# A change to a kernel

A Trainium2 kernel in Tile. Each change is traced through the code before it is run; then its result is given, and at the end why.

## The inputs

From the reference program:

~~~python
D_MODEL = 1024
BATCH = 1
SEQ = 1024
DEPTH = 1
HEAD_DIM = 64
ATTN_GROUPS = ((128, 1), (512, 4), (2048, 16))
N_GROUPS = len(ATTN_GROUPS)
ATTN_HEADS_PER_GROUP = 4
ATTN_GROUP_WIDTH = ATTN_HEADS_PER_GROUP * HEAD_DIM
Q_BLOCK = 128
ROPE_THETA = 10000.0
RWKV_HEADS = 8
RWKV_WIDTH = RWKV_HEADS * HEAD_DIM
DECAY_LORA = 32
ICLR_LORA = 32
GATE_LORA = 96
RWKV_GN_EPS = 64e-5
D_FF = 4 * D_MODEL
PLE_DIM = 256
NORM_EPS = 1e-6
ATTN_QKV_COLS = 3 * N_GROUPS * ATTN_GROUP_WIDTH
RWKV_SPLITS = (RWKV_WIDTH, 2 * RWKV_WIDTH, 3 * RWKV_WIDTH,
               3 * RWKV_WIDTH + DECAY_LORA, 3 * RWKV_WIDTH + DECAY_LORA + ICLR_LORA)
RWKV_COLS = 3 * RWKV_WIDTH + DECAY_LORA + ICLR_LORA + GATE_LORA
GATE_COLS = 2 * D_MODEL
IN_COLS = ATTN_QKV_COLS + RWKV_COLS + GATE_COLS
kernel_name = 'hybrid_dilated_attn_rwkv7_gated_block'
~~~

The reference program's inputs, by name, type and shape:

~~~text
x: float32 [1, 1024, 1024]
p: float32 [1, 1, 1024, 256]
mix_pre_norm: float32 [1, 1024]
w_in: float32 [1, 1024, 6048]
rwkv_mu: float32 [1, 1696]
rwkv_w0: float32 [1, 512]
rwkv_w2: float32 [1, 32, 512]
rwkv_a0: float32 [1, 512]
rwkv_a2: float32 [1, 32, 512]
rwkv_g2: float32 [1, 96, 512]
rwkv_k_k: float32 [1, 512]
rwkv_k_a: float32 [1, 512]
rwkv_r_k: float32 [1, 8, 64]
rwkv_ln_w: float32 [1, 512]
rwkv_ln_b: float32 [1, 512]
w_attn_up: float32 [1, 256, 1024]
w_rwkv_up: float32 [1, 512, 1024]
w_out: float32 [1, 1024, 1024]
mix_post_norm: float32 [1, 1024]
ffn_pre_norm: float32 [1, 1024]
w_ff_in: float32 [1, 1024, 4096]
w_ff_out: float32 [1, 4096, 1024]
ffn_post_norm: float32 [1, 1024]
w_ple: float32 [1, 256, 1024]
w_ple_gate: float32 [1, 1024, 1024]
ple_post_norm: float32 [1, 1024]
~~~

## The kernel

This version passes the check below. Parts that the changes do not touch are left out, as marked.

~~~python
import math
from contextlib import ExitStack
import numpy as np
import concourse.bass as bass
import concourse.tile as tile
from concourse import mybir
from concourse._compat import with_exitstack
F32 = mybir.dt.float32
F32R = mybir.dt.float32r
AF = mybir.ActivationFunctionType
OP = mybir.AluOpType
AX = mybir.AxisListType
PSUM = bass.MemoryType.PSUM
DRAM = bass.MemoryType.DRAM
D = 1024
T = 1024
KT = D // 128
HD = 64
DILS = (1, 4, 16)
CH = 64
NCH = T // CH
RW = 512
NU = RW // 128
FF = 4096
EPS = 1e-6
GN_EPS = 64e-5
DECAY = math.exp(-0.5)
SCALE = HD ** -0.5
NEG = -1e30
MM = 0.2135
TABLE = {AF.Exp: 0, AF.Sqrt: 1, AF.Sigmoid: 2, AF.Tanh: 2}
C_ID, C_MASK, C_BLK, C_RST, C_EPS, C_GN = 0, 128, 256, 384, 448, 449
N_CS0 = 450
C_BAND, C_BD, C_SEL = N_CS0, N_CS0 + 256, N_CS0 + 384
N_CST = C_SEL + 768
P_MUR, P_MUK, P_MUV, P_MUX, P_W0, P_A0, P_KK, P_KA, P_RK, P_LW, P_LB = (
    0, 4, 8, 12, 14, 18, 22, 26, 30, 34, 38)
N_PRM = 42
class Engine:
    def __init__(self, eng, order, fixed, per):
        self.eng, self.order, self.fixed, self.per = eng, order, fixed, per
        self.end, self.table = 0.0, None
    def __getattr__(self, name):
        f = getattr(self.eng, name)
        def call(*a, **kw):
            n = max(math.prod(x.shape[1:]) for x in a if hasattr(x, "shape"))
            o = self.order
            us = self.fixed + n * self.per
            if name == "activation" and a[2] in TABLE and self.table != TABLE[a[2]]:
                us += 1.3
                self.table = TABLE[a[2]]
            self.end = max(self.end, o.t) + us
            o.dep = max(self.end, o.dep + us, o.t + 0.2 + us)
            return f(*a, **kw)
        return call
class Order:
    def __init__(self):
        self.t = self.dep = 0.0
        self.chains = []
        self.dense = []
        self.cur = self.nxt = None
        self.busy = {}
    def spawn(self, gen, prio=1, after=0.0):
        self.chains.append([self.t + after, prio, gen])
        self.chains.sort(key=lambda c: c[1])
    def add(self, body, load=None, gate=None, late=False):
        self.dense.append((gate, load, body, late))
    def pick(self):
        for i, (gate, load, body, late) in enumerate(self.dense):
            if gate() if gate else i == 0:
                del self.dense[i]
                return body(*load()) if load else body(), late
        return None
    def ahead(self):
        if self.nxt is None:
            self.nxt = self.pick()
    def fill(self):
        if self.cur is None:
            self.cur, self.nxt = self.nxt or self.pick(), None
            if self.cur is None:
                return False
            if not self.cur[1]:
                self.ahead()
        try:
            self.dep = self.t
            d = next(self.cur[0])
        except StopIteration:
            self.cur = None
            return self.fill()
        self.t += d
        self.dep = self.t
        return d > 0
    def run(self):
        while self.chains or self.cur or self.dense or self.nxt:
            for c in self.chains:
                if c[0] <= self.t:
                    try:
                        self.dep = self.t
                        d = next(c[2])
                        c[0] = self.dep + 0.2 if d is None else self.t + d
                    except StopIteration:
                        self.chains.remove(c)
                    break
            else:
                if not self.fill():
                    self.t = max(self.t + 0.1, min((c[0] for c in self.chains), default=0.0))
                    assert self.t < 1e4
    def until(self, t):
        return max(t - self.t, 0.0) + 0.3
    def free(self, *tags):
        while any(self.busy.get(g, 0.0) > self.t for g in tags):
            yield max(min(self.busy.get(g, 0.0) for g in tags) - self.t, 0.05)
    def first(self, tags):
        return min(tags, key=lambda g: self.busy.get(g, 0.0))
    def hold(self, tag):
        self.busy[tag] = self.dep + 0.2
@with_exitstack
def layer(ctx: ExitStack, tc: tile.TileContext, x, pT, wz, wup, w_out, wff1, w_ff2, w_ple, w_pleg,
          lora, prm, gains, cst, rope, out):
    nc = tc.nc
    PE, SY = nc.tensor, nc.sync
    sch = Order()
    V = Engine(nc.vector, sch, 0.07, 0.00104)
    S = Engine(nc.scalar, sch, 0.18, 0.0007)
    G = Engine(nc.gpsimd, sch, 0.08, 0.0022)
    ctx.enter_context(tc.manual_schedule(engines={mybir.EngineType.PE}))
    const = ctx.enter_context(tc.tile_pool(name="const", bufs=1))
    small = ctx.enter_context(tc.tile_pool(name="small", bufs=4))
    wpool = ctx.enter_context(tc.tile_pool(name="w", bufs=2))
    dram = ctx.enter_context(tc.tile_pool(name="dram", bufs=1, space=DRAM))
    o_scr = [dram.tile([128, T], F32, name=f"oscr{w}") for w in range(NU)]
    g_scr = [dram.tile([128, T], F32, name=f"gscr{j}") for j in range(16)]
    h_scr = [dram.tile([128, D], F32, name=f"hscr{i}") for i in range(8)]
    sa_scr = [dram.tile([128, T], F32, name=f"sascr{w}") for w in range(2 * NU)]
    bv_scr = [dram.tile([128, T], F32, name=f"bvscr{w}") for w in range(NU)]
    og_scr = [dram.tile([128, T], F32, name=f"ogscr{w}") for w in range(NU)]
    done = set()
    def mm(out_, a, b, us, start=True, stop=True):
        PE.matmul(out_, a, b, start=start, stop=stop)
        sch.t += us
        sch.dep = sch.t
    def tr(out_, a, us, idn=None):
        PE.transpose(out_, a, ident if idn is None else idn)
        sch.t += us
        sch.dep = sch.t
    def mm3(ps, pairs):
        n = len(pairs)
        for i, (ah, al, bh, bl) in enumerate(pairs):
            PE.matmul(ps, ah, bh, start=i == 0, stop=False)
            yield MM
            PE.matmul(ps, ah, bl, start=False, stop=False)
            yield MM
            PE.matmul(ps, al, bh, start=False, stop=i == n - 1)
            yield MM
    def now(gen):
        for us in gen:
            sch.t += us
            sch.dep = sch.t
    def wait(cond):
        while not cond():
            yield 0.3
    def chain_bank(shape, name, tags=("m0", "m1")):
        tag = sch.first(tags)
        yield from sch.free(tag)
        return psum.tile(shape, F32, name=name, tag=tag), tag
    def wload(src, n=1024):
        raw = wpool.tile([128, 1024], F32, name="wr")
        SY.dma_start(raw[:, :n], src)
        hi = wpool.tile([128, 1024], F32R, name="wh")
        S.activation(hi[:, :n], raw[:, :n], AF.Copy)
        lo = wpool.tile([128, 1024], F32R, name="wl")
        G.tensor_tensor(lo[:, :n], raw[:, :n], hi[:, :n], OP.subtract)
        return hi, lo
    def rstd_of(ss, name):
        r = small.tile([128, 1], F32, name=name)
        S.activation(r, ss, AF.Sqrt, bias=eps, scale=1.0 / D)
        V.reciprocal(r, r)
        return r
    psum = ctx.enter_context(tc.tile_pool(name="ps", bufs=1, space=PSUM))
    ust = ExitStack()
    upool = ust.enter_context(tc.tile_pool(name="u", bufs=1, side="right"))
    uT = [[upool.tile([128, KT, 512], F32R, name=f"u{p}{h}") for h in range(2)] for p in "hl"]
    def zbank():
        return psum.tile([128, 512], F32, name="z", tag="z", bufs=3)
    def zhalf(ps, hi, lo, h):
        yield from mm3(ps, [(hi[:, k * 128:k * 128 + 128], lo[:, k * 128:k * 128 + 128],
                             uT[0][h][:, k, :], uT[1][h][:, k, :]) for k in range(KT)])
    edges = const.tile([128, 2], F32, name="edges")
    zl = [[], []]
    with tc.tile_pool(name="xin", bufs=1) as xp:
        xts = [xp.tile([128, D], F32, name=f"xt{i}") for i in range(8)]
        def load_x(*tiles):
            for i in tiles:
                SY.dma_start(xts[i], x[i * 128:(i + 1) * 128, :])
        g1 = xp.tile([1, D], F32, name="g1")
        SY.dma_start(g1, gains[0:1, :])
        load_x(0)
        cs = const.tile([128, N_CS0], F32, name="cs")
        SY.dma_start(cs, cst[:, 0:N_CS0])
        ident = cs[:, C_ID:C_ID + 128]
        eps = cs[:, C_EPS:C_EPS + 1]
        load_x(1)
        one = xp.tile([1, 128], F32, name="one")
        V.memset(one, 1.0)
        warm = xp.tile([1, 128], F32, name="warm")
        S.activation(warm, one, AF.Sqrt)
        g0 = xp.tile([128, D], F32, name="g0")
        for b, c in enumerate((slice(0, 512), slice(512, 1024))):
            ps = psum.tile([128, 512], F32, name="gb", tag=f"s{b + 2}")
            mm(ps, one, g1[:, c], 0.86)
            S.activation(g0[:, c], ps, AF.Copy)
        tp = [0]
        ub = {}
        def stats(i):
            ss = small.tile([128, 1], F32, name="ss")
            us = xp.tile([128, D], F32, name="us", bufs=4)
            S.activation(us, xts[i], AF.Square, accum_out=ss)
            ub[i] = us, rstd_of(ss, "rs")
        def u_tile(i):
            h, ts = i // 4, slice((i % 4) * 128, (i % 4) * 128 + 128)
            us, r = ub[i]
            V.scalar_tensor_tensor(us, xts[i], r, g0, op0=OP.mult, op1=OP.mult)
            for b in range(2):
                ps = psum.tile([128, 4, 128], F32, name="tp", tag=("m0", "m1", "s1", "s2")[tp[0] % 4])
                tp[0] += 1
                for k in range(4):
                    tr(ps[:, k, :], us[:, (4 * b + k) * 128:(4 * b + k + 1) * 128], 0.11)
                o = (slice(None), slice(4 * b, 4 * b + 4), ts)
                S.activation(uT[0][h][o], ps, AF.Copy)
                V.tensor_tensor(uT[1][h][o], ps, uT[0][h][o], OP.subtract)
        def z_quarter(n, q):
            h, ts = q // 2, slice((q % 2) * 256, (q % 2) * 256 + 256)
            if q % 2 == 0:
                zl[h].append(psum.tile([128, 512], F32, name="z", tag="s3") if h and n else zbank())
            hi, lo = wl[n]
            now(mm3(zl[h][n][:, ts], [(hi[:, k * 128:k * 128 + 128], lo[:, k * 128:k * 128 + 128],
                                       uT[0][h][:, k, ts], uT[1][h][:, k, ts]) for k in range(KT)]))
        stats(0)
        stats(1)
        u_tile(0)
        wl = [wload(wz[0])]
        load_x(2)
        u_tile(1)
        stats(2)
        wl.append(wload(wz[1]))
        load_x(3, 4, 5, 6, 7)
        pr = const.tile([128, N_PRM], F32, name="pr")
        SY.dma_start(pr, prm)
        omu = const.tile([128, 14], F32, name="omu")
        V.tensor_scalar(omu, pr[:, 0:14], -1.0, 1.0, op0=OP.mult, op1=OP.add)
        oka = const.tile([128, NU], F32, name="oka")
        V.tensor_scalar(oka, pr[:, P_KA:P_KA + NU], -1.0, 1.0, op0=OP.mult, op1=OP.add)
        for q in range(4):
            for n in range(2):
                i = 2 * q + 2 + n
                z_quarter(n, q)
                if i < 7:
                    stats(i + 1)
                if i < 8:
                    u_tile(i)
    rt = ctx.enter_context(tc.tile_pool(name="rt", bufs=1, reuse_waits="tile"))
    TAGN = {"BT": 2048, "TM0": 4096, "TM1": 4096, "AR0": 2048, "AR1": 2048, "BK": 2048, "UV": 2048,
            "v": 1024, "r": 1024, "k": 1024, "Ep": 1024, "En": 1024, "a": 1024, "kk": 1024,
            "px": 1024, "pg": 512, "ex": 512, "py": 512, "gst": 512}
    BUFS = {"gst": 2}
    def rtile(shape, name, tag, dt=F32):
        n = 1
        for d in shape[1:]:
            n *= d
        assert n <= TAGN[tag], (shape, tag)
        return rt.tile(shape, dt, name=name, tag=tag, bufs=BUFS.get(tag, 1))
    def shift_half(dst, ps, h, mu, om, edge):
        lo, hi = h * 512, h * 512 + 512
        S.activation(dst[:, lo:hi], ps, AF.Copy, scale=om)
        if h == 0:
            V.tensor_copy(edge, ps[:, 511:512])
        else:
            V.scalar_tensor_tensor(dst[:, lo:lo + 1], edge, mu, dst[:, lo:lo + 1], op0=OP.mult, op1=OP.add)
        V.scalar_tensor_tensor(dst[:, lo + 1:hi], ps[:, 0:511], mu, dst[:, lo + 1:hi],
                               op0=OP.mult, op1=OP.add)
    def add_z(wi, evac, gate=None):
        def body(hi, lo):
            for h in range(2):
                ps = zbank()
                yield from zhalf(ps, hi, lo, h)
                evac(h, ps)
        sch.add(body, lambda: wload(wz[wi]), gate)
    def add_gate(j):
        def evac(h, ps):
            st = rtile([128, 512], "gst", "gst")
            S.activation(st, ps, AF.Copy)
            SY.dma_start(g_scr[j][:, h * 512:(h + 1) * 512], st)
        add_z(32 + j, evac, lambda: True)
    wst = rtile([128, RW], "wst", "py")
    SY.dma_start(wst, lora[0:128])
    wsh = rtile([128, RW], "wsh", "ex", F32R)
    V.tensor_copy(wsh, wst)
    V.tensor_tensor(wsh[64:96], wst[64:96], wsh[64:96], OP.subtract)
    a2l = rtile([128, RW], "a2l", "pg", F32R)
    V.tensor_tensor(a2l[96:128], wst[96:128], wsh[96:128], OP.subtract)
    g2 = rtile([128, RW], "g2", "BK")
    g2r = rtile([128, 2, RW], "g2r", "UV", F32R)
    SY.dma_start(g2[0:96], lora[128:224])
    V.tensor_copy(g2r[0:96, 0], g2[0:96])
    V.tensor_tensor(g2r[0:96, 1], g2[0:96], g2r[0:96, 0], OP.subtract)
    xw = rtile([128, T], "xw", "px")
    xg = rtile([128, T], "xg", "Ep")
    for h in range(2):
        for n, t in ((0, xw), (1, xg)):
            ps = zl[h][n]
            c = slice(P_MUX + n, P_MUX + n + 1)
            shift_half(t, ps, h, pr[:, c], omu[:, c], edges[:, n:n + 1])
    xwh = rtile([128, T], "xwh", "AR1", F32R)
    xgr = rtile([128, 2, T], "xgr", "BT", F32R)
    xgh, xgl = xgr[:, 0], xgr[:, 1]
    lst = rtile([128, 8, 512], "lst", "TM1")
    def lora_out():
        S.activation(xw[0:96], xw[0:96], AF.Tanh)
        S.activation(xwh, xw, AF.Copy)
        V.tensor_tensor(xwh[32:64], xw[32:64], xwh[32:64], OP.subtract)
        S.activation(xg[0:96], xg[0:96], AF.Sigmoid)
        S.activation(xgh, xg, AF.Copy)
        V.tensor_tensor(xgl[0:96], xg[0:96], xgh[0:96], OP.subtract)
        V.tensor_tensor(xgh[96:128], xg[96:128], xgh[96:128], OP.subtract)
        yield 8.0
        i = 0
        for w in range(NU):
            sl = slice(w * 128, w * 128 + 128)
            for n in range(3):
                dst = (sa_scr[2 * w], sa_scr[2 * w + 1], og_scr[w])[n]
                for h in range(2):
                    hs = slice(h * 512, h * 512 + 512)
                    ps, tag = yield from chain_bank([128, 512], "lo", ("m0", "m1", "s1", "s2", "s3"))
                    if n == 0:
                        mm(ps, wsh[0:96, sl], xwh[0:96, hs], MM)
                    elif n == 1:
                        mm(ps, wsh[96:128, sl], xwh[96:128, hs], MM, stop=False)
                        mm(ps, wsh[96:128, sl], xgh[96:128, hs], MM, start=False, stop=False)
                        mm(ps, a2l[96:128, sl], xwh[96:128, hs], MM, start=False)
                    else:
                        now(mm3(ps, [(g2r[0:96, 0, sl], g2r[0:96, 1, sl], xgh[0:96, hs], xgl[0:96, hs])]))
                    st = lst[:, i % 8]
                    i += 1
                    if n < 2:
                        bc = (P_W0, P_A0)[n] + w
                        S.activation(st, ps, AF.Sigmoid, bias=pr[:, bc:bc + 1])
                    else:
                        S.activation(st, ps, AF.Copy)
                    sch.hold(tag)
                    SY.dma_start(dst[:, hs], st)
                    if w:
                        yield 1.0
            done.add(("lo", w))
    RKV = {}
    def add_rkv(w):
        RKV[w] = {}
        for n, nm, pc in ((0, "r", P_MUR), (1, "k", P_MUK), (2, "v", P_MUV)):
            def evac(h, ps, nm=nm, pc=pc):
                d = RKV[w]
                if h == 0:
                    d["x" + nm] = rtile([128, T], nm, nm)
                    d["e" + nm] = small.tile([128, 1], F32, name="edge")
                shift_half(d["x" + nm], ps, h, pr[:, pc + w:pc + w + 1], omu[:, pc + w:pc + w + 1],
                           d["e" + nm])
                if h:
                    d[nm] = d["x" + nm]
            add_z(2 + 3 * w + n, evac, lambda nm=nm: w == 0 or (nm, w - 1) in done)
    blk = cs[:, C_BLK:C_BLK + 128]
    mask = cs[:, C_MASK:C_MASK + 128]
    rst = cs[:, C_RST:C_RST + 64]
    def head_sums(src, hs):
        ps, tag = yield from chain_bank([128, 512], "hs")
        mm(ps, blk, src[:, hs], 0.86)
        return ps, tag
    halves = (slice(0, 512), slice(512, 1024))
    SB3 = [const.tile([128, 128], F32, name=f"S{i}") for i in range(2)]
    for t in SB3:
        V.memset(t, 0.0)
    c3 = lambda t: t.rearrange("p (c t) -> p c t", c=NCH)
    U = {}
    def elementwise(w):
        yield from wait(lambda: ("lo", w) in done)
        pc = lambda c: pr[:, c + w:c + w + 1]
        En = rtile([128, T], "En", "En")
        Ep = rtile([128, T], "Ep", "Ep")
        a = rtile([128, T], "a", "a")
        SY.dma_start(En, sa_scr[2 * w])
        SY.dma_start(a, sa_scr[2 * w + 1])
        yield from wait(lambda: "r" in RKV[w] and "k" in RKV[w])
        r, k = RKV[w]["r"], RKV[w]["k"]
        AR = rtile([128, NCH, 128], "AR", f"AR{w % 2}")
        BK = rtile([128, NCH, 128], "BK", "BK")
        kk = rtile([128, T], "kk", "kk")
        S.activation(kk, k, AF.Square, scale=pc(P_KK))
        d0 = sch.dep
        S.activation(BK[:, :, 64:128], c3(a), AF.Identity, scale=pc(P_KA), bias=oka[:, w:w + 1])
        for c in range(NCH):
            V.tensor_tensor_scan(Ep[:, c * 64:c * 64 + 64], rst, En[:, c * 64:c * 64 + 64], 0.0,
                                 op0=OP.mult, op1=OP.add)
        d1 = sch.dep
        yield sch.until(d0)
        ps, tag = yield from chain_bank([128, 512], "hs")
        for i in range(8):
            mm(ps[:, 2 * i:2 * i + 2], kk[:, i * 128:(i + 1) * 128], cs[:, C_BLK:C_BLK + 128:64], 0.215)
        rn = small.tile([128, 16], F32, name="rn", bufs=1)
        V.tensor_scalar(rn, ps[:, 0:16], 1e-24, None, op0=OP.max)
        sch.hold(tag)
        S.activation(rn, rn, AF.Sqrt)
        V.reciprocal(rn, rn)
        for b in range(2):
            S.activation(kk[:, halves[b]].rearrange("p (a c) -> p a c", c=64),
                         rn[:, 8 * b:8 * b + 8, None].to_broadcast([128, 8, 64]), AF.Copy)
        d0 = sch.dep
        V.tensor_tensor(BK[:, :, 64:128], BK[:, :, 64:128], c3(k), OP.mult)
        sch.dep = max(d1, S.end)
        S.activation(En, Ep, AF.Exp, scale=DECAY)
        S.activation(Ep, Ep, AF.Exp, scale=-DECAY)
        d1 = sch.dep
        wc = small.tile([128, NCH], F32, name="wc", bufs=2)
        V.tensor_copy(wc, Ep[:, 63::64])
        G.tensor_tensor(BK[:, :, 0:64], c3(a), c3(En), OP.mult)
        G.tensor_tensor(AR[:, :, 64:128], c3(r), c3(Ep), OP.mult)
        d2 = sch.dep
        yield sch.until(d0)
        for hs in halves:
            ps, tag = yield from chain_bank([128, 512], "bc")
            for i in range(4):
                tr(ps[:, i * 128:(i + 1) * 128], kk[:, hs][:, i * 128:(i + 1) * 128], 0.11)
            V.scalar_tensor_tensor(kk[:, hs], k[:, hs], pc(P_KK), ps, op0=OP.mult, op1=OP.mult)
            sch.hold(tag)
        done.add(("k", w))
        sch.dep = max(sch.dep, d1)
        V.scalar_tensor_tensor(AR[:, :, 1:64], c3(kk)[:, :, 1:64], -1.0, c3(Ep)[:, :, 0:63],
                               op0=OP.mult, op1=OP.mult)
        V.tensor_scalar(AR[:, :, 0], kk[:, 0::64], -1.0, None, op0=OP.mult)
        V.tensor_tensor(BK[:, :, 64:128], BK[:, :, 64:128], c3(En), OP.mult)
        yield None
        V.tensor_tensor(BK[:, :, 0:64], BK[:, :, 0:64], c3(kk), OP.mult)
        TM = rtile([128, 2, NCH, 128], "TM", f"TM{w % 2}")
        yield sch.until(max(sch.dep, d2))
        for g in range(4):
            cg = slice(4 * g, 4 * g + 4)
            for h in range(2):
                hp = slice(64 * h, 64 * h + 64)
                yield from sch.free(f"m{h}")
                ps = psum.tile([128, 4, 128], F32, name="A", tag=f"m{h}")
                for c in range(4):
                    mm(ps[:, c, :], BK[hp, 4 * g + c, :], AR[hp, 4 * g + c, :], 0.215)
                V.tensor_tensor(TM[:, h, cg, :], ps, mask[:, None, :].to_broadcast([128, 4, 128]), OP.mult)
                sch.hold(f"m{h}")
# ... lines 451 to 455 left out
    def bonus(w, r):
        yield from wait(lambda: "v" in RKV[w])
        v = RKV[w]["v"]
        pss = []
        for hs in halves:
            ps, tag = yield from head_sums(r, hs)
            V.tensor_tensor(r[:, hs], ps, v[:, hs], OP.mult)
            sch.hold(tag)
        SY.dma_start(bv_scr[w], r)
        done.add(("r", w))
    def invert(w):
        TA = U[w]["TM"][:, :, :, 0:64].rearrange("p h c t -> p (h c) t")
        Mp = rtile([64, 32, 32], "Mp", "a")
        X = rtile([64, 32, 32], "X", "kk")
# ... lines 470 to 484 left out
        TQ = rtile([64, 32, 32], "TQ", "Ep")
# ... lines 486 to 491 left out
        for b in range(2):
            ps, tag = yield from chain_bank([128, 16, 32], "tq")
            for i in range(16):
                p = 16 * b + i
                mm(ps[32:64, i, :], TA[0:32, p, 32:64], TQ[0:32, p, :], 0.09)
            V.tensor_copy(TQ[32:64, 16 * b:16 * b + 16, :], ps[32:64])
            sch.hold(tag)
        yield None
        for b in range(2):
            ps, tag = yield from chain_bank([128, 16, 32], "tr")
            for i in range(16):
                p = 16 * b + i
                mm(ps[0:32, i, :], TQ[32:64, p, :], TA[32:64, p, 32:64], 0.09)
            V.tensor_copy(TA[0:32, 16 * b:16 * b + 16, 32:64], ps[0:32])
            sch.hold(tag)
        done.add(("T", w))
    def before_scan(w):
# ... lines 509 to 511 left out
        UV = d["UV"] = rtile([128, NCH, 128], "UV", "UV")
        BT = d["BT"] = rtile([128, NCH, 128], "BT", "BT")
# ... lines 514 to 529 left out
    def scan(w):
# ... lines 531 to 535 left out
        for c in range(NCH):
            if c % 4 == 0:
                tag = ("s1", "s3")[(c // 4) % 2]
                yield from sch.free(tag)
                zy = psum.tile([128, 4, 128], F32, name="zy", tag=tag)
            q = zy[:, c % 4, :]
            if c:
                mm(q, AR[:, c, :], St, 0.215, stop=False)
            for h in range(2):
                hv = slice(64 * h, 64 * h + 64)
                mm(q[0:64, hv], TM[64:128, h, c, 0:64], UV[64:128, c, hv], 0.107, start=c == 0 and h == 0,
                   stop=h == 1)
            zs = small.tile([64, 128], F32, name="zs", bufs=2)
            V.tensor_copy(zs, q[0:64])
            d0 = sch.dep
            if 0 < c < NCH - 1:
                sw = small.tile([128, 128], F32, name="sw", bufs=1)
                S.activation(sw, St, AF.Copy, scale=wc[:, c:c + 1])
            yield sch.until(d0)
            u = psum.tile([64, 128], F32, name="uu", tag="s2")
            for h in range(2):
                hv = slice(64 * h, 64 * h + 64)
                mm(u[:, hv], TM[0:64, h, c, 0:64], zs[:, hv], 0.107)
            V.tensor_copy(UV[0:64, c, :], u)
            yield None
            if c < NCH - 1:
                s3 = psum.tile([128, 64], F32, name="s3", tag="s2")
                for h in range(2):
                    hp = slice(64 * h, 64 * h + 64)
                    mm(s3[hp, :], BT[:, c, hp], UV[:, c, hp], 0.107)
            for h in range(2):
                hv = slice(64 * h, 64 * h + 64)
                mm(q[64:128, hv], TM[:, h, c, 64:128], UV[:, c, hv], 0.107, start=c == 0 and h == 0,
                   stop=h == 1)
            if c < NCH - 1:
# ... lines 571 to 585 left out
    def post(w, i, zy, yq):
# ... lines 587 to 593 left out
        mc = small.tile([128, 8], F32, name="mc", bufs=2)
# ... lines 595 to 603 left out
        vc = small.tile([128, 8], F32, name="vc", bufs=2)
# ... lines 605 to 610 left out
        ps, tag = yield from chain_bank([128, 4, 64], "yt")
# ... lines 612 to 620 left out
    def prepare(w):
        yield from elementwise(w)
        yield from invert(w)
    def rwkv():
        yield from prepare(0)
        for w in range(NU):
            yield from wait(lambda: ("T", w) in done)
            yield from before_scan(w)
            if w + 1 < NU:
                sch.spawn(prepare(w + 1), 1)
            yield from scan(w)
    GORD = (2, 1, 0)
    A = {}
    rope_t, MD, NAT = {}, {}, {}
    def attn_ok(n, x):
        if n == 0:
            return ("S", NU - 2) in done and ("T", NU - 1) in done and (x < 2 or ("v", NU - 1) in done)
        if n == 1:
            return ("T", NU - 1) in done and attn_ok(0, x) and (x < 2 or ("vk", 0) in done)
        return ("B", n - 2) in done and (x < 2 or ("vk", n - 1) in done)
    def add_attn(n):
# ... lines 642 to 644 left out
        L = T // d
        base = 14 + (g * 2 + hp) * 3
        A[n] = {}
        def permuted(dst, ps, h):
            S.activation(dst.rearrange("p (r i) -> p i r", r=d)[:, h * (L // 2):(h + 1) * (L // 2), :],
                         ps.rearrange("p (i r) -> p i r", r=d), AF.Copy)
# ... lines 651 to 668 left out
        def v_evac(h, ps):
            if h == 0:
                A[n]["vx"] = rtile([128, T], "v", "v")
            permuted(A[n]["vx"], ps, h)
            if h == 1:
                A[n][2] = A[n]["vx"]
                A[n]["t"] = sch.dep
# ... lines 676 to 678 left out
    def attention():
# ... lines 680 to 683 left out
        def stat(n=4):
            c = col[0]
            col[0] += 8 * n
            return st[:, c:c + 8 * n].rearrange("p (a b) -> p a b", b=n)
        OTA = rtile([128, 2, 2, T], "OTA", "TM0")
        OTB = rtile([128, 2, 2, T], "OTB", "TM1")
        OT = {g: (OTA[:, 0], OTA[:, 1], OTB[:, 0])[i] for i, g in enumerate(GORD)}
        SB = rtile([128, 4, 2, 256], "SB", "BK")
        PB = rtile([128, 4, 4, 128], "PB", "UV")
        vkb = rtile([128, 2, 8, 128], "vkb", "BT")
        def turn(n):
            yield from wait(lambda: 2 in A[n])
            yield sch.until(A[n]["t"])
            for b in range(2):
                ps, tag = yield from chain_bank([128, 4, 128], "av", ("s1", "s2"))
                for i in range(4):
                    tr(ps[:, i, :], A[n][2][:, (4 * b + i) * 128:(4 * b + i + 1) * 128], 0.107)
                S.activation(vkb[:, n % 2, 4 * b:4 * b + 4, :], ps, AF.Copy)
                sch.hold(tag)
            done.add(("vk", n))
# ... lines 704 to 718 left out
    def unit(n, g, hp, o, vk, SB, PB, amask):
        d = DILS[g]
        L = T // d
        q, k = A[n][0], A[n][1]
        band, bdm = amask[:, 0:256], amask[:, 256:384]
        B = {}
        def scores(b0):
            yield from sch.free("m0", "m1")
            sps = [psum.tile([128, 2, 256], F32, name="sc", tag=f"m{h}") for h in range(2)]
            for b in (b0, b0 + 1):
# ... lines 729 to 731 left out
                for h in range(2):
                    hs = slice(64 * h, 64 * h + 64)
                    mm(sps[h][:, b % 2, :w_], q[hs, b * 128:(b + 1) * 128], k[hs, k0:k0 + w_], w_ / 600)
                B[b] = (first, w_, k0)
            for b in (b0, b0 + 1):
# ... lines 737 to 744 left out
                nm = small.tile([128, 2], F32, name="nm")
# ... lines 746 to 751 left out
        for b0 in range(0, 8, 2):
            if b0 < 6:
                yield from scores(b0 + 2)
            for b in (b0, b0 + 1):
# ... lines 756 to 759 left out
                tp = psum.tile([128, 4, 128], F32, name="pt", tag=tag)
# ... lines 761 to 763 left out
                P = PB[:, b % 4]
# ... lines 765 to 770 left out
            for b in (b0, b0 + 1):
                P, nk, k0, t1 = B[b]
                yield sch.until(t1)
                if b % 4 == 0:
                    yield from sch.free("s3")
                    po = psum.tile([128, 4, 128], F32, name="po", tag="s3")
                for h in range(2):
                    hs = slice(64 * h, 64 * h + 64)
                    for j in range(nk):
                        mm(po[hs, b % 4, :], vk[:, k0 // 128 + j, hs], P[:, 2 * h + j, :], 0.215,
                           start=j == 0, stop=j == nk - 1)
            if b % 4 == 3:
# ... lines 783 to 807 left out
        ps, tag = yield from chain_bank([128, 64], "rc")
# ... lines 809 to 814 left out
    def combine(OT, OA, stat):
# ... lines 816 to 851 left out
        for b in range(2):
            hs = halves[b]
            for hp in range(2):
                o = OA[:, hp, hs]
                for g in (2, 1, 0):
                    ps, tag = yield from chain_bank([128, 512], "cb", ("m0", "m1", "s3"))
                    mm(ps, sel[0:64, 2 * g + hp, :], row[:, hs], MM)
                    x_ = OT[g][:, hp, hs]
                    if g == 2:
# ... lines 861 to 871 left out
    E_RN = 3.5
    SC_Z, SC_U, SC_S = 0.6, 0.6, 0.9
    AT_E, AT_P = 2.6, 0.9
# ... lines 875 to 885 left out
    def mgpool():
        if not mg_:
            ust.close()
            mg_["p"] = ctx.enter_context(tc.tile_pool(name="mg", bufs=1, side="right", reuse_waits="tile"))
        return mg_["p"]
    def mtile(p, h, shape, name, dt):
        return mgpool().tile(shape, dt, name=name, tag=f"mt{p}{h}")
# ... lines 893 to 895 left out
    def bank(tags=("s1", "s2", "s3")):
        zi[0] += 1
        return psum.tile([128, 512], F32, name="bk", tag=tags[zi[0] % len(tags)])
    def load_or(w, eng):
        raw = wpool.tile([128, 1024], F32, name="wr")
        SY.dma_start(raw, o_scr[w])
        hl = rtile([128, 2, T], "orw", ("AR0", "AR1", "BK", "UV")[w], F32R)
        S.activation(hl[:, 0], raw, AF.Copy)
        eng.tensor_tensor(hl[:, 1], raw, hl[:, 0], OP.subtract)
        orT[w] = (hl[:, 0], hl[:, 1])
    def merge(j):
        def load():
            hi, lo = wload(wup[j], 768)
            if j % 2 == 0:
                gt = [rtile([128, T], "g", t) for t in ("a", "kk")]
            else:
                gt2 = rtile([128, 2, T], "g", "BT")
                gt = [gt2[:, 0], gt2[:, 1]]
            for n in range(2):
                SY.dma_start(gt[n], g_scr[2 * j + n])
                S.activation(gt[n], gt[n], AF.Sigmoid)
            return hi, lo, gt
        def body(hi, lo, gt):
# ... lines 919 to 925 left out
            for h, hs in enumerate(halves):
                ps = bank(("s1", "s2"))
                yield from mm3(ps, [wk[2 + i] + (orT[i][0][:, hs], orT[i][1][:, hs]) for i in range(NU)])
                V.tensor_tensor(gr[:, hs], gr[:, hs], ps, OP.mult)
            for h, hs in enumerate(halves):
                while ("A", h) not in done or sch.t < OA_t[h]:
                    yield 0.0
                if mT[0][h] is None:
                    for p in range(2):
                        mT[p][h] = mtile("hl"[p], h, [128, KT, 512], f"mt{p}{h}", F32R)
                ps = zbank()
                yield from mm3(ps, [wk[i] + (oh[:, hs], ol[:, hs]) for i, (oh, ol) in enumerate(oaT)])
                V.tensor_tensor(ga[:, hs], ga[:, hs], ps, OP.mult)
# ... lines 939 to 946 left out
    GA, GB = ("TM0", "TM1"), ("AR0", "AR1", "BK", "UV")
    GC = ("BT", "r", "k", "Ep", "En", "a", "kk")
    def pieces(tags, name, dt):
        out_ = []
        for tag in tags:
            n = TAGN[tag] // 1024
            t = rtile([128, n, 1024], name, tag, dt)
            out_ += [t[:, i] for i in range(n)]
        return out_
    class Split:
        def __init__(self, pcs):
            self.p = [k2(t) for t in pcs]
        def __getitem__(self, key):
            _, k, t = key
            return self.p[k // 2][:, k % 2, t]
    def wsplit(raw_src, outs, shape=None, eng=G):
        raw = wpool.tile([128, 1024], F32, name="wr")
        raw = k2(raw) if shape else raw
        SY.dma_start(raw, raw_src)
        for hi, lo, sl in outs:
            S.activation(hi, raw if sl is None else raw[:, sl], AF.Copy)
            eng.tensor_tensor(lo, raw if sl is None else raw[:, sl], hi, OP.subtract)
    def wo_half(c, tags):
        pcs = pieces(tags, f"wo{c}", F32R)
        res = []
        for i in range(4):
            hi, lo = k2(pcs[i]), k2(pcs[4 + i])
            wsplit(w_out[256 * i:256 * i + 256, halves[c]].rearrange("(k p) c -> p k c", p=128),
                   [(hi, lo, None)], 2, V)
            res += [(hi[:, k, :], lo[:, k, :]) for k in range(2)]
        return res
    def tok(i):
        return i // 4, slice((i % 4) * 128, (i % 4) * 128 + 128)
    wo = {}
    y0 = {}
    ss0 = const.tile([128, 8], F32, name="ss0")
    def out_0(i):
        def body():
            h, ts = tok(i)
            if i == 1:
                wo[1] = wo_half(1, GB)
            ps = zbank()
            yield from mm3(ps, [(mT[0][h][:, k, ts], mT[1][h][:, k, ts]) + wo[0][k] for k in range(KT)])
            if i % 2 == 0:
                y0[i // 2] = rtile([128, 2, 512], "y0", ("r", "k", "Ep", "En")[i // 2])
            y = y0[i // 2][:, i % 2]
            V.tensor_copy(y, ps)
            jk = rtile([128, 512], "jk", "gst")
            S.activation(jk, y, AF.Square, accum_out=ss0[:, i:i + 1])
        sch.add(body)
    def out_1(i):
        def body():
            h, ts = tok(i)
            if i == 0:
# ... lines 1001 to 1006 left out
                fT[0][0], fT[1][0] = Split(pc[0:4]), Split(pc[4:8])
            ps = zbank()
            SY.dma_start(gn["x"][i % 2], x[i * 128:(i + 1) * 128, :])
            yield from mm3(ps, [(mT[0][h][:, k, ts], mT[1][h][:, k, ts]) + wo[1][k] for k in range(KT)])
# ... lines 1011 to 1014 left out
    def ss2(srcs, jks):
        sc = small.tile([128, 2], F32, name="sc")
        for c in range(2):
            S.activation(jks[c], srcs[c], AF.Square, accum_out=sc[:, c:c + 1])
        ss = small.tile([128, 1], F32, name="ss")
        V.tensor_tensor(ss, sc[:, 0:1], sc[:, 1:2], OP.add)
        return rstd_of(ss, "rs")
# ... lines 1022 to 1038 left out
    def mixed(i, ps):
# ... lines 1040 to 1046 left out
        ss = small.tile([128, 1], F32, name="ss")
# ... lines 1048 to 1064 left out
    NG = FF // 512
    def ff1_half(ps, hi, lo, h):
        return mm3(ps, [(hi[:, k * 128:(k + 1) * 128], lo[:, k * 128:(k + 1) * 128],
                         fT[0][h][:, k, slice(0, 512)], fT[1][h][:, k, slice(0, 512)]) for k in range(KT)])
    def ff1_evac(ps, j, h):
        if not h1:
            for p in range(2):
                h1.append(mtile("hl"[p], 1, [128, 4, 2, 512], f"h1{p}", F32R))
        f1 = rtile([128, 512], "f1", "gst")
        f2 = rtile([128, 512], "f2", ("ex", "py")[h])
        S.activation(f1, ps, AF.Relu)
        V.tensor_tensor(f2, f1, f1, OP.mult)
        S.activation(h1[0][:, j, h, :], f2, AF.Copy)
        V.tensor_tensor(h1[1][:, j, h, :], f2, h1[0][:, j, h, :], OP.subtract)
    def load_w2(g, k):
        if not w2:
            w2.extend(pieces(GB, "w2", F32R))
        r0 = (4 * g + k) * 128
        wsplit(w_ff2[r0:r0 + 128, :], [(w2[k], w2[4 + k], full)])
    def ff1(g, j):
        def body(hi, lo):
            for h in range(2):
                ps = zbank()
                yield from ff1_half(ps, hi, lo, h)
                ff1_evac(ps, j, h)
            load_w2(g, j)
        sch.add(body, lambda: wload(wff1[4 * g + j]))
    def ff1_first():
        def body(w_a, w_b):
            for h in range(2):
                while sch.t < t_f.get(4 * h + 3, 1e9):
                    yield 0.0
                for j, w in enumerate((w_a, w_b)):
                    if h and j:
                        sch.ahead()
                    ps = zbank()
                    yield from ff1_half(ps, *w, h)
                    ff1_evac(ps, j, h)
            for j in range(2):
                load_w2(0, j)
# ... lines 1105 to 1123 left out
    P = {}
    def last_weights():
        pg = pieces(GA, "wpg", F32R)
        P["wpg"] = [[Split(pg[4 * p:4 * p + 4]), mtile("hl"[p], 0, [128, KT, 512], "wpg", F32R)]
                    for p in range(2)]
        wpg = P["wpg"]
        for k in range(KT):
            wsplit(w_pleg[k * 128:(k + 1) * 128, :],
                   [(wpg[0][c][:, k, slice(0, 512)], wpg[1][c][:, k, slice(0, 512)], halves[c])
                    for c in range(2)])
        P["g3"] = rtile([128, D], "g3", "v")
        SY.dma_start(P["g3"], gains[3:4, :].to_broadcast([128, D]))
    def ple_weights():
        pq = pieces(GB, "pq", F32R)
        P["p"], P["w"] = (pq[0:2], pq[2:4]), (pq[4:6], pq[6:8])
        P["sg"] = mtile("h", 1, [128, 4, D], "sgr", F32)
        P["jk"] = mtile("l", 1, [128, 4, D], "jkr", F32)
        P["g4"] = P["jk"][:, 0]
        SY.dma_start(P["g4"], gains[4:5, :].to_broadcast([128, D]))
        for k in range(2):
            wsplit(pT[k * 128:(k + 1) * 128, :], [(P["p"][0][k], P["p"][1][k], full)])
            wsplit(w_ple[k * 128:(k + 1) * 128, :], [(P["w"][0][k], P["w"][1][k], full)])
    hT = {}
    def finish(i):
# ... lines 1148 to 1156 left out
        hi = wpool.tile([128, KT, 128], F32R, name="wh")
        lo = wpool.tile([128, KT, 128], F32R, name="wl")
        yield from put_T(a, hi, lo, 0)
        hT[i] = (hi, lo, sch.dep + 0.1)
    def gate_mm(i):
        def body():
            if i == 0:
                ple_weights()
            hi, lo, t0 = hT[i]
            wpg = P["wpg"]
            for c in range(2):
                ps = zbank()
                yield from mm3(ps, [(hi[:, k, :], lo[:, k, :], wpg[0][c][:, k, slice(0, 512)],
                                     wpg[1][c][:, k, slice(0, 512)]) for k in range(KT)])
                S.activation(P["sg"][:, i % 4, halves[c]], ps, AF.Sigmoid)
            done.add(("G", i))
        sch.add(body, None, lambda: i in hT and sch.t >= hT[i][2])
    def e_mm(i):
        def body():
            ts = slice(i * 128, i * 128 + 128)
            sg = P["sg"][:, i % 4]
            sc = small.tile([128, 2], F32, name="sc")
# ... lines 1179 to 1185 left out
            ss = small.tile([128, 1], F32, name="ss")
# ... lines 1187 to 1194 left out
    M_LAT, P_LAT = 7.5, 6.0
# ... lines 1196 to 1212 left out
_INS = ["x", "pT", "wz", "wup", "w_out", "wff1", "w_ff2", "w_ple", "w_pleg", "lora", "prm", "gains",
        "cst", "rope"]
def _constants():
# ... lines 1216 to 1238 left out
    for g, d in enumerate(DILS):
        order = np.arange(T).reshape(T // d, d).T.reshape(-1)
        rope[g, 0] = np.tile(cos[:, order], (4, 1))
        rope[g, 1] = np.tile(np.concatenate([-sin[:, order], sin[:, order]]), (2, 1))
    return c, rope
def _tiles(w, cols):
    k, n = w.shape[0] // 128, w.shape[1] // 128
    return np.ascontiguousarray(w.reshape(k, 128, n, 128).transpose(2, 1, 0, 3).reshape(n, 128, k * 128))
def _layout(inp):
    g = {k: np.asarray(v) for k, v in inp.items()}
    w = g["w_in"][0]
    A, R = 3 * 768, 1696
    wa, wr, wg = w[:, :A], w[:, A:A + R], w[:, A + R:]
# ... lines 1252 to 1290 left out
def kernel(**inputs):
# ... lines 1292 to 1297 left out
    for name in _INS:
        a = np.ascontiguousarray(lay[name])
        arrays[f"in_{name}_dram"] = a
        args.append(nc.dram_tensor(f"in_{name}_dram", a.shape, mybir.dt.from_np(a.dtype),
                                   kind="ExternalInput").ap())
    args.append(nc.dram_tensor("out_0_dram", (T, D), F32, kind="ExternalOutput").ap())
# ... lines 1304 to 1308 left out
~~~

## The check

Each version is built for the chip and then run in the instruction-level simulator with its race detector on. The run must end, and the outputs must be finite and agree with the reference within bounds. A version can fail by a data race, a semaphore race, a deadlock, NaN or inf, wrong values, a read of memory that it has not written, or a refusal by the build. The simulator fills memory that was never written with NaN and refuses most reads of bytes that still belong to an earlier tile. Tile gives a tile its slot at its first write; tiles of one tag take their slots in the order in which the code first writes them, while other ready work may be reordered; a deadlock over slots is found when the kernel is built.

## Change 1, to the kernel above

~~~diff
--- before.py
+++ after.py
@@ -194,21 +194,26 @@
                 SY.dma_start(xts[i], x[i * 128:(i + 1) * 128, :])
         g1 = xp.tile([1, D], F32, name="g1")
         SY.dma_start(g1, gains[0:1, :])
-        load_x(0)
+        load_x(0, 1)
         cs = const.tile([128, N_CS0], F32, name="cs")
         SY.dma_start(cs, cst[:, 0:N_CS0])
         ident = cs[:, C_ID:C_ID + 128]
         eps = cs[:, C_EPS:C_EPS + 1]
-        load_x(1)
         one = xp.tile([1, 128], F32, name="one")
         V.memset(one, 1.0)
         warm = xp.tile([1, 128], F32, name="warm")
         S.activation(warm, one, AF.Sqrt)
+        def keep_warm(n):
+            keep = zbank()[:, 0:128]
+            for i in range(n):
+                mm(keep, one, one, 0.107)
+        keep_warm(9)
         g0 = xp.tile([128, D], F32, name="g0")
         for b, c in enumerate((slice(0, 512), slice(512, 1024))):
             ps = psum.tile([128, 512], F32, name="gb", tag=f"s{b + 2}")
             mm(ps, one, g1[:, c], 0.86)
             S.activation(g0[:, c], ps, AF.Copy)
+        keep_warm(20)
         tp = [0]
         ub = {}
         def stats(i):
@@ -237,10 +242,12 @@
                                        uT[0][h][:, k, ts], uT[1][h][:, k, ts]) for k in range(KT)]))
         stats(0)
         stats(1)
-        u_tile(0)
         wl = [wload(wz[0])]
         load_x(2)
+        u_tile(0)
+        keep_warm(4)
         u_tile(1)
+        keep_warm(8)
         stats(2)
         wl.append(wload(wz[1]))
         load_x(3, 4, 5, 6, 7)
~~~

### Trace

1. Hunks in order.
 - `load_x(0, 1)` replaces `load_x(0)` and the later `load_x(1)`. The DMA into `xts[1]` now precedes the one into `cs` on the SP queue.
 - `keep_warm(n)` is new. It takes one `zbank()` tile (tag "z", bufs=3), slices columns 0:128, and issues n matmuls `mm(keep, one, one, 0.107)`. It is called with 9 before the `gb` loop and with 20 after it.
 - `u_tile(0)` moves below `wl = [wload(wz[0])]` and `load_x(2)`. `keep_warm(4)` follows `u_tile(0)` and `keep_warm(8)` follows `u_tile(1)`.

2. DMA order. Does anything read `cs` or `xts` before its load is written in code? `ident` and `eps` are slices of `cs`, first used by `rstd_of` in `stats(0)` and by `tr` in `u_tile(0)`, both after the `cs` DMA. `xts[0]`, `xts[1]` and `xts[2]` are loaded before `stats(0)`, `stats(1)` and `stats(2)`. The helper loops over `*tiles`, so two arguments give two DMAs to two distinct tiles. The moved read set is covered.

3. Operands of the new matmul. `one` is `[1, 128]` F32 in SBUF, filled by `V.memset(one, 1.0)` above the first call. As stationary operand it gives K=1, M=128; as moving operand N=128; the output `[128, 128]` is 512 bytes per partition, inside one 2 KiB bank. Are two reads of one tile legal? The Trainium skill gives TensorE separate SBUF read ports for the two operands, and both are only reads. The existing `mm(ps, one, g1[:, c], 0.86)` has the same K=1 F32 form. Names: `zbank`, `mm` and `one` are all defined earlier than the call.

4. PSUM space. Tags are z with 3 slots, plus m0, m1, s1, s2, s3 with one each: 8 banks. `zbank` adds no tag and no size; the total stays at 8.

5. Slots of tag z, by hand.
 - keep 1 (9 matmuls): slot 0. keep 2 (20): slot 1. keep 3 (4): slot 2. keep 4 (8): needs a freed slot, that of keep 1.
 - Then `z_quarter`: q=0 n=0 and n=1 take two tiles; q=1 uses the same ones; q=2 n=0 takes a third; q=2 n=1 goes to tag "s3" because `h and n` is true.
 
 Could keep 4 wait for ever? The only accessors of keep 1 are nine TensorE matmuls issued earlier in program order; nothing reads it. Its release depends on no later instruction. By the first `z_quarter`, all four keep tiles have their last access behind them on TensorE, so the three long-lived z tiles find all three slots. They are held until `shift_half`, before the next `zbank` in `add_z`, as earlier. No cycle.

6. A slice of an unnamed tile: `keep = zbank()[:, 0:128]` drops the handle while the slice lives on. `pieces` also keeps only `t[:, i]` after rebinding `t`, and those slices are written much later. The matmuls on `keep` follow immediately.

7. Stale accumulate bits. Could the ones left in columns 0:128 enter z? `keep` matmuls use start=True, stop=True. `mm3` begins with `start=i == 0`, which clears the bits over the bank and overwrites. q=0 covers 0:256 and q=1 covers 256:512, each with its own start, so every column read by `shift_half` is overwritten. The q=1 start clears bits of the finished q=0 group, which receives no further accumulation. Values are unaffected.

8. Bank conflicts. The keep banks are touched only by TensorE until `shift_half` reads z. The writes between tiles of one slot are all TensorE, full 128-column outputs from row tile 0 or the full array; the Trainium skill says matmuls complete in program order. There is no reader of another engine to race.

9. `u_tile(0)` moved. `wload(wz[0])` uses wpool tiles "wr", "wh", "wl", first of two slots each, and does not touch `us`, `uT` or PSUM. Order of the `tp` tags is unchanged: `u_tile(0)` takes m0, m1; `u_tile(1)` takes s1, s2. The s2 tile waits for the `gb` evacuation, already in code above. `us` has 4 slots and still holds at most three at `stats(2)`. `uT` for q=0 is written by `u_tile(0)` and `u_tile(1)` before `z_quarter(0, 0)`.

10. Clock of `Order`. The 41 matmuls add 41 × 0.107 = 4.39 to `sch.t`. Could this reorder later chains harmfully? Chains use relative waits (`until`, `free`) and `done` flags guard the data; the only absolute bound is `assert self.t < 1e4`. A shifted emission order still carries Tile's dependencies. Part of the later bodies is left out (`before_scan`, `attention`, `finish`), so a slot order there cannot be fully checked; the printed gates show none that depends on the start time.

11. Weighing. The riskiest new access is keep 4 and the z tiles reusing keep slots; the TensorE-only accessors in `keep_warm` and `start=i == 0` in `mm3` close it. A small remainder is a possible shift of the emission order. The forecast is a pass.

Verdict before the run: it passes the check (chance of passing: 93 in 100).

### Result

The version passed the check.

## Why change 1 passed

A near version deadlocked:

~~~text
DeadlockException: Deadlock detected!
Tile tp_220 (needed by I-221, InstMatmult from kernel.py::143) is waiting for a slot of tag 's1' of pool 'ps' (bufs=1); all of that tag's slots are held by keep_144.
Tile us_382 (needed by I-383, InstActivation from kernel.py::54) is waiting for a slot of tag 'us' (without tag= or offset=, a tile's tag is its name) of pool 'xin' (bufs=4); all of that tag's slots are held by us_188, us_243, us_291, us_337.
Tile wr_747 (needed by I-748, InstDMACopy from kernel.py::168) is waiting for a slot of tag 'wr' (without tag= or offset=, a tile's tag is its name) of pool 'w' (bufs=2); all of that tag's slots are held by wr_626, wr_632.
[cut]
~~~

From that version to this one:

~~~diff
--- before.py
+++ after.py
@@ -204,6 +204,6 @@
         warm = xp.tile([1, 128], F32, name="warm")
         S.activation(warm, one, AF.Sqrt)
-        keep = psum.tile([128, 128], F32, name="keep", tag="s1")
         def keep_warm(n):
+            keep = zbank()[:, 0:128]
             for i in range(n):
                 mm(keep, one, one, 0.107)
~~~

The risk was a warm-up tile holding a PSUM bank across a later tile's first write. In the near version one `keep` with `tag="s1"` served every `keep_warm` call. `u_tile(0)` takes m0 and m1; `u_tile(1)` begins with s1. But `keep_warm(8)`, which also writes `keep`, comes after `u_tile(1)`, and TensorE is under `tc.manual_schedule`. The first `tp` of `u_tile(1)` therefore needed a slot whose last user stood behind it. The message names the pair: `tp_220` waits for 's1', held by `keep_144`. That `tp_220` is that tile is likely, from the code order. The waits on `us` and `wr` are likely consequences.

Here `keep = zbank()[:, 0:128]` takes a fresh tile inside each call. Its only users are that call's matmuls, so nothing later holds its release. The four keep tiles cycle through the three z slots, and the three long-lived z tiles of `z_quarter` are first written afterwards; the fourth goes to "s3". Values hold because `mm3` starts each quarter with `start=i == 0`, overwriting columns 0:256 and then 256:512.

The rule, from the message and the code: a `bufs=1` slot cannot pass on while its holder's last use follows the waiter on an engine kept in program order, as TensorE is here.

The trace in hindsight. Step 5 decided it: each keep tile's accessors all lie inside one call, so `keep` cannot hold a bank across `u_tile`. Its slot count and the 41 matmuls, 4.387 on the `Order` clock, recount correctly.

Step 10's "the only absolute bound is `assert self.t < 1e4`" stands for the printed code: in `sch.t < t_f.get(4 * h + 3, 1e9)` the 1e9 is only the default for an entry not yet in `t_f`, and it lies beyond the assert. Step 10 rested partly on left-out bodies; the pass settles its doubt about a possible shift of the emission order for this build. The check says nothing about whether the warm-up gains time on a chip (not run).

To carry over. When filler matmuls are spread between PSUM users on a manually ordered TensorE, check, under a `bufs=1` tag, that the filler tile's last write comes before the next first write under its tag; one tile kept across calls holds its bank until the last call.
